# A change to a kernel

A Trainium2 kernel in raw Bass. Each change is traced through the code before it is run; then its result is given, and at the end why.

## The inputs

From the reference program:

~~~python
D_MODEL = 2048
BATCH = 1
SEQ = 256
DEPTH = 1
GRID_W = 64
CTX_LEN = 256
MIX_W = D_MODEL
GDN_W = MIX_W // 2
HYENA_W = MIX_W - GDN_W
GDN_HEADS = 8
GDN_HEAD_DIM = GDN_W // GDN_HEADS
GDN_CONV = 5
GDN_CHUNK = 64
HYENA_CONV = 3
HYENA_EMB = 33
HYENA_FILTER_W = 64
HYENA_DECAY_TARGET = 1e-2
HYENA_FAST_PCT = 0.3
HYENA_SLOW_PCT = 1.5
D_FF = ((8 * D_MODEL // 3 + 255) // 256) * 256
EPS = 1e-6
COL_K = 0
COL_V = COL_K + GDN_W
COL_Q = COL_V + GDN_W
COL_BETA = COL_Q + GDN_W
COL_Z = COL_BETA + 4 * GDN_HEADS
COL_HY = COL_Z + GDN_W
IN_COLS = COL_HY + 3 * HYENA_W
kernel_name = "hybrid_gdn_hyena_prefix_dit_block"
~~~

The reference program's inputs, by name, type and shape:

~~~text
x: float32 [1, 256, 2048]
c: float32 [1, 2048]
ctx: float32 [1, 256, 2048]
c_ctx: float32 [2048]
w_mod: float32 [1, 2048, 12288]
b_mod: float32 [1, 12288]
norm_pre_mix: float32 [1, 2048]
norm_post_mix: float32 [1, 2048]
norm_pre_ffn: float32 [1, 2048]
norm_post_ffn: float32 [1, 2048]
w_in: float32 [1, 2048, 7200]
conv_qkv: float32 [1, 5, 3072]
a_log: float32 [1, 2, 8]
dt_bias: float32 [1, 2, 8]
gdn_norm: float32 [1, 128]
conv_hy: float32 [1, 3, 3072]
conv_hy_b: float32 [1, 3072]
filt_w1: float32 [1, 33, 64]
filt_b1: float32 [1, 64]
filt_freq1: float32 [1, 64]
filt_w2: float32 [1, 64, 64]
filt_b2: float32 [1, 64]
filt_freq2: float32 [1, 64]
filt_w3: float32 [1, 64, 64]
filt_b3: float32 [1, 64]
filt_freq3: float32 [1, 64]
filt_w4: float32 [1, 64, 2048]
hyena_bias: float32 [1, 1024]
w_out: float32 [1, 2048, 2048]
w_gate: float32 [1, 2048, 5632]
w_up: float32 [1, 2048, 5632]
w_down: float32 [1, 5632, 2048]
~~~

## The kernel

This version passes the check below. Parts that the changes do not touch are left out, as marked.

~~~python
from contextlib import ExitStack
import numpy as np
import concourse.bass as bass
from concourse import mybir
F32 = mybir.dt.float32
F32R = mybir.dt.float32r
BF16 = mybir.dt.bfloat16
I32 = mybir.dt.int32
ALU = mybir.AluOpType
ACT = mybir.ActivationFunctionType
AXX = mybir.AxisListType.X
P = 128
D = 2048
KT_N = D // P
SEQ = 256
TOK = 512
CH = 128
NCHUNK = TOK // CH
HEADS = 8
HD = 128
HY_CH = 1024
FF = 5632
FF_T = FF // P
EPS = 1e-6
KW, HW_ = 5, 3
EMB = 33
FW = 64
PI_IN = float(np.nextafter(np.float32(np.pi), np.float32(0)))
TILE = 2048
ORDER = ((2, 3, 0, 1), (3, 2, 1, 0))
LEVELS = (1, 2, 4, 8, 16, 32, 64)
RAW_SLOTS, SPLIT_SLOTS = 3, 2
HEAD_TILES = 7
RAW_OF_HEAD = [0, 1, 2, 0, 1, 2, 1]
RAW_OF_4 = [0, 1, 2, 1]
class Phase:
    def __init__(self, name, n, iters, raw=None, split=None):
        self.name, self.n, self.iters = name, n, iters
        self.raw = raw or [j % RAW_SLOTS for j in range(n)]
        self.split = split or [j % SPLIT_SLOTS for j in range(n)]
class Stream:
    def __init__(self, phases):
        self.phases, base = {p.name: p for p in phases}, 0
        raw, split = [], []
        for p in phases:
            p.base = base
            raw += p.raw * p.iters
            split += p.split * p.iters
            base += p.n * p.iters
        self.raw, self.splits = raw, split
        self.total = base
    def tile(self, p, i, j):
        return p.base + p.n * i + j
    def gap(self, slots, t):
        return next((t - u for u in range(t - 1, -1, -1) if slots[u] == slots[t]), None)
    def free(self, slots, p, i, j):
        if isinstance(i, int):
            g = self.gap(slots, self.tile(p, i, j))
        else:
            g = min(self.gap(slots, self.tile(p, n, j)) for n in range(p.iters))
        return None if g is None else self.tile(p, i, j) - g + 1
    def plan(self):
        self.release = []
        for u in range(self.total):
            v = next((v for v in range(u - 1, -1, -1) if self.splits[v] == self.splits[u]), -1)
            self.release.append(max([v] + self.release[-1:]))
    def at(self, t):
        p = next(p for p in reversed(list(self.phases.values())) if t >= p.base)
        return p, (t - p.base) // p.n, (t - p.base) % p.n
    def refill(self, p, i, j):
        if isinstance(i, int):
            t = self.tile(p, i, j)
            return [self.at(u) for u in range(t + 1, min(t + 3, self.total)) if self.release[u] == t]
        found = None
        for n in range(p.iters - 1):
            t = self.tile(p, n, j)
            ahead = [u - t for u in range(t + 1, t + 3) if self.release[u] == t]
            if found is None:
                found = ahead
            if found != ahead:
                raise ValueError(f"{p.name}: tile {j} is followed by {found} and {ahead}")
        return [(p, i + (j + a) // p.n, (j + a) % p.n) for a in found]
    def landed(self, p, i, j):
        s = p.raw[j]
        before = sum(1 for t in range(p.base) if self.raw[t] == s)
        return 16 * (before + p.raw.count(s) * i + p.raw[:j + 1].count(s))
def levels_mask():
    i, j = np.arange(CH)[:, None], np.arange(CH)[None, :]
    return np.stack([((i // (2 * s)) == (j // (2 * s))) & ((i // s) % 2 == 1) & ((j // s) % 2 == 0) for s in LEVELS])
def host_constants():
# ... lines 91 to 98 left out
    C, S = np.cos(t * w), np.sin(t * w)
# ... lines 100 to 113 left out
def build(nc, A, out):
    ctx = ExitStack()
    with ctx:
        base0 = (nc.sbuf_base + 63) // 64 * 64
        KB = 1024
        def at(name, kb, shape, dt=F32):
            return nc.alloc_sbuf_tensor_at(name, shape, dt, offset=base0 + int(kb * KB))
        def sem(name):
            return ctx.enter_context(nc.semaphore(name))
# ... lines 123 to 133 left out
        modc = at("mod", 128, [P, 2, 96])
        bmod = at("bmod", 128.75, [P, 96])
# ... lines 136 to 138 left out
        cvec = at("c_vec", 130.5, [P, 3, 2 * KT_N])
# ... lines 140 to 161 left out
        att, qe, bS = ([at(f"{n}{d}", G0_ + 17 + q + 14 * d, [P, 2, P]) for d in range(2)]
                       for q, n in enumerate(("attn", "qe", "S")))
        xc = at("xc", 156, [P, KT_N, TOK])
        xsq = at("x_sq", 188, [P, 2, TOK])
        rr = at("rms", 192, [P, 3, TOK])
        rows = at("mod_rows", 198, [2, TOK])
        mraw = at("w_mod_raw", 0, [P, 8, TILE])
        mpiece = at("w_mod_piece", 201.0625, [P, 2, 512])
        macc = at("w_mod_sum", 205.0625, [P, 512])
        gb = at("gate_rows", 156, [P, 3, TOK])
        dft = at("dft", 32, [P, 4, 2, SEQ])
        kri = at("k_re_im", 40, [P, 2, 2, HY_CH])
        win = at("window", 56, [P, 2, HY_CH])
        filt = at("filt", 156, [P, 2, 2 * HY_CH])
        ab = at("taps_sum_diff", 172, [P, 2, 2, HY_CH])
        pp = at("prod", 188, [P, 2, 2, HY_CH])
        fm = at("filter_mlp", 188, [FW, 4, SEQ])
        fw = at("filter_w", 192, [FW, 3 * FW + 2 * HY_CH])
        hb0 = at("hy_bias", 202, [1, HY_CH])
        fv = at("filter_v", 201, [FW, 8])
        mh = at("mix_hi", 0, [P, KT_N, SEQ], F32R)
        ml = at("mix_lo", 16, [P, KT_N, SEQ], F32R)
        hyt = at("hy_products", 156, [P, 4, 512])
        yb = at("y_buf", 172, [P, HEADS, SEQ])
        xres = at("x_res", 32, [P, KT_N, SEQ])
        ot = at("proj_out", 48, [P, KT_N, SEQ])
        r2 = at("rms2", 164, [P, 3, SEQ])
        osq = at("o_sq", 167, [P, 2, SEQ])
        h2f = at("h2_unshifted", 170, [P, KT_N, SEQ])
        h2h = at("h2_hi", 0, [P, KT_N, SEQ], F32R)
        h2l = at("h2_lo", 16, [P, KT_N, SEQ], F32R)
        fhi = at("ff_hi", 131.75, [P, FF_T, SEQ], F32R)
        flo = (at("ff_lo_a", 48, [P, 12, SEQ], F32R), at("ff_lo_b", 175.75, [P, 32, SEQ], F32R))
# ... lines 195 to 201 left out
        G = [ctx.enter_context(nc.psum_tensor(f"g{i}", [P, 512], F32)) for i in range(6)]
        O = [ctx.enter_context(nc.psum_tensor(f"o{i}", [P, 512], F32)) for i in range(2)]
        GA = Phase("gates", 1, 1, [2], [1])
        H0, H = Phase("head0", 7, 1, RAW_OF_HEAD), Phase("heads", 7, 7, RAW_OF_HEAD)
        W0, W = Phase("out0", 2, 1), Phase("out", 2, 7)
        Fa0, Fa, Fb = Phase("ffa0", 4, 1, RAW_OF_4), Phase("ffa", 4, 5, RAW_OF_4), Phase("ffb", 4, 16, RAW_OF_4)
        DN = Phase("down", 8, 8)
        st = Stream([GA, H0, H, W0, W, Fa0, Fa, Fb, DN])
        st.plan()
        N_CONST, N_AUX = 10, 9
# ... lines 212 to 214 left out
        DNK = 11
# ... lines 216 to 222 left out
        mod_used, rows_out, rows_t, mod_cols = sem("mod_tile_used"), sem("mod_rows_out"), sem("mod_rows_t"), sem("mod_cols")
        piece_landed = [sem(f"mod_piece_landed{s}") for s in range(2)]
        piece_done, macc_used = (sem("mod_piece_done"), sem("mod_sum_used"))
        scal_ready, hx_ready, h_hi, h_lo = sem("scales_ready"), sem("h_ctx_scaled"), sem("h_hi_ready"), sem("h_lo_ready")
        gates_mm, gates_act, gates_dve, gates_t, gates_tab = (sem("gates_product"), sem("gates_act"), sem("gates_dve"),
# ... lines 228 to 234 left out
        dn_free, dn_sq, dn_sum, fin = sem("down_bank_free"), sem("down_sq"), sem("down_sq_used"), sem("result_ready")
        VS = ["hv", "zs", "norm", "bv", "dmax", "A", "B0f", "B0b", "attn", "z1", "B1f", "B1b"] + [
            x for l in range(1, 7) for x in ([f"B{l + 1}f", f"B{l + 1}b"] if l < 6 else ["ks"]) + [f"L{l}f", f"L{l}b"]] + [
                  f"{w}{n}{d}" for n in range(4) for w, ds_ in (("vt", "fb"), ("s", "fb")) for d in ds_ if not (w == "s" and n == 3)
              ] + ["osum", "o", "mix"]
        AS = ["tz", "ss", "kt", "exp"] + [f"X{l}{d}" for l in range(1, 7) for d in "fb"] + [
            f"vn{n}{d}" for n in range(4) for d in "fb"] + ["of", "os"]
        CS = ["ck", "k", "cv", "v", "cq", "q", "x1", "xv", "x0"]
        HOPS = 28
        PIECES = {**{s: (s - 1,) for s in range(1, 17)}, **{s: (2 * s - 20, 2 * s - 19) for s in range(18, 26)}}
        HOP_SLOT = (0, 3, 4, 6, 7, 8, 9, 10, 11, 12, 13, 14, 15, 16, 17, 18, 19, 19, 20, 20, 21, 21, 22, 22, 23, 23, 24, 27)
        VI, AI, CI = ({n: k for k, n in enumerate(x)} for x in (VS, AS, CS))
        def wait_conv(e, h, name):
            e.wait_ge(conv_st, h * len(CS) + (CI[name] + 1))
        def wait_dve(e, h, name):
            e.wait_ge(dve_st, h * len(VS) + (VI[name] + 1))
        def wait_act(e, h, name):
            e.wait_ge(act_st, h * len(AS) + (AI[name] + 1))
        def wait_hop(e, h, k):
            e.wait_ge(hop_done, h * HOPS + (k + 1))
        def bc(a, n=P):
            return a.unsqueeze(2).broadcast_to([a.shape[0], a.shape[1], n])
        def mid(a, m=NCHUNK):
            return a.unsqueeze(1).broadcast_to([a.shape[0], m, a.shape[1]])
        IDN, TRI, ONES = sq[:, 0], (sq[:, 1], sq[:, 2]), sq[:, 3]
        flat = lambda t: t[:].rearrange("p a b -> p (a b)")
        def newton(e, y, x, t):
            e.tensor_scalar(y.bitcast(I32), x.bitcast(I32), -0.5, float(0x5F3759DF), ALU.mult, ALU.add)
            e.drain()
            for _ in range(3):
                e.tensor_tensor(t, y, y, ALU.mult)
                e.drain()
                e.scalar_tensor_tensor(out=t, in0=t, scalar=-0.5, in1=x, op0=ALU.mult, op1=ALU.mult)
                e.drain()
                last = e.scalar_tensor_tensor(out=y, in0=t, scalar=1.5, in1=y, op0=ALU.add, op1=ALU.mult)
                e.drain()
            return last
        def split_hi(e, p, i, j):
            e.wait_ge(landed[p.raw[j]], st.landed(p, i, j))
            e.copy(whi[p.split[j]][:, :size(p)], raw[p.raw[j]][:, :size(p)]).then_inc(hi_ready, 1)
        def split_lo(e, p, i, j):
            e.wait_ge(hi_ready, st.tile(p, i, j) + 1)
            e.tensor_tensor(wlo[p.split[j]][:, :size(p)], raw[p.raw[j]][:, :size(p)],
                            whi[p.split[j]][:, :size(p)].bitcast(F32), ALU.subtract).then_inc(lo_ready, 1)
        def refill(e, split, p, i, j):
            e.wait_ge(w_used, st.tile(p, i, j) + 1)
            for u in st.refill(p, i, j):
                split(e, *u)
        def tile_done(e, p, i, j):
            e.wait_ge(w_used, st.tile(p, i, j) + 1)
        def tile_ready(e, p, i, j):
            e.wait_ge(hi_ready, st.tile(p, i, j) + 1)
            e.wait_ge(lo_ready, st.tile(p, i, j) + 1)
        def mm3(e, o, s, kk, xh, xl, first, last):
            a, b = whi[s][:, kk * P:(kk + 1) * P], wlo[s][:, kk * P:(kk + 1) * P]
            e.matmul(o, a, xh, start=first, stop=False)
            e.matmul(o, a, xl, start=False, stop=False)
            return e.matmul(o, b, xh, start=False, stop=last)
        block = ctx.enter_context(nc.Block())
        def mod_column_sum(pe, n, bank):
            pe.wait_ge(piece_done, 16 * n + 16)
            for b in range(4):
                last = pe.matmul(bank[:, SEQ + b:SEQ + b + 1], macc[:, b * P:(b + 1) * P], ONES[:, 0:1], start=True, stop=True)
            last.then_inc(macc_used, 1)
        def gdn_pe(pe, h, k):
            last = None
            both = ((0, "f"), (1, "b"))
            if k == 0:
                wait_conv(pe, h, "q")
                wait_dve(pe, h, "hv")
                for c in range(NCHUNK):
                    pe.transpose(G[0][:, c * P:(c + 1) * P], silu[0][:, c // 2, (c % 2) * P:(c % 2 + 1) * P], IDN)
# ... lines 307 to 310 left out
                for d in range(2):
                    for c in range(NCHUNK):
                        last = pe.matmul(G[3 + d][:, c * P:(c + 1) * P], gst[:, d, c:c + 1].broadcast_to([P, P]),
                                         TRI[d], start=True, stop=True)
            elif k == 1:
                wait_dve(pe, h, "norm")
# ... lines 317 to 332 left out
            elif k < 16:
                lv, second = 1 + (k - 4) // 2, (k - 4) % 2
                for d, n in both:
                    if not second:
                        wait_dve(pe, h, f"B{lv}{n}")
                        wait_dve(pe, h, f"L{lv - 1}{n}" if lv > 1 else "z1")
                        for c in range(NCHUNK):
                            last = pe.matmul(G[3 * d][:, c * P:(c + 1) * P], bB[d][:, c], bZ[d][:, c], start=True, stop=True)
# ... lines 341 to 346 left out
            elif k < 27:
                n, what = (0, k - 15) if k < 18 else (1 + (k - 18) // 3, (k - 18) % 3)
                for d, m in both:
                    c = ORDER[d][n]
                    if what == 0:
                        wait_dve(pe, h, f"s{n - 1}{m}")
                        last = pe.matmul(G[3 * d][:, P:2 * P], kT[:, c], bS[d][:, n % 2], start=True, stop=True)
                    elif what == 1:
                        wait_dve(pe, h, f"vt{n}{m}")
                        last = pe.matmul(G[3 * d][:, 0:P], bZ[d][:, c], bB[d][:, 0], start=True, stop=True)
                    else:
                        wait_act(pe, h, f"vn{n}{m}")
                        if c < 2:
                            oo = G[3 * d + 2][:, c * P:(c + 1) * P]
                            pe.matmul(oo, qe[d][:, c], bS[d][:, n % 2], start=True, stop=False)
                            last = pe.matmul(oo, att[d][:, c], bB[d][:, 1], start=False, stop=True)
                        if n < 3:
                            if n == 0:
                                wait_dve(pe, h, "ks")
                            last = pe.matmul(G[3 * d + 1][:, 0:P], bA[d][:, c], bB[d][:, 1], start=True, stop=True)
            else:
                wait_dve(pe, h, "o")
                for c in range(2):
                    last = pe.transpose(G[1][:, c * P:(c + 1) * P], bX[0][:, c], IDN)
            if k in (15, 27):
                mod_column_sum(pe, 2 * h + (k == 27), G[5] if k == 15 else G[1])
                pe.drain().then_inc(hop_done, 1)
            else:
                last.then_inc(hop_done, 1)
        def head_piece(pe, p, i, h, slot):
            j, q = slot // 4, slot % 4
            n = TOK if j < 2 else SEQ
            if q == 0:
                tile_ready(pe, p, i, j)
                first = isinstance(h, int) and h == 0
                if j == 0 and not first:
                    pe.wait_ge(evac, 8 * h - 1)
                elif j == 1 and not first:
                    pe.wait_ge(evac, 8 * h)
                elif j >= 2:
# ... lines 387 to 391 left out
        def head_pe(pe, p, i, h, g):
            for slot in range(28):
                if h is not None:
                    head_piece(pe, p, i, h, slot)
                if g is not None:
                    for k in range(HOPS):
                        if HOP_SLOT[k] == slot:
                            gdn_pe(pe, g, k)
            if h is not None:
                wait_conv(pe, h, "xv")
                pe.wait_ge(evac, 8 * h + 6)
                for t in range(2):
                    last = pe.transpose(O[1][:, t * P:(t + 1) * P], cx1[:, t * P:(t + 1) * P], IDN)
                last.then_inc(uh_t, 1)
        @block.tensor
        def _(pe):
# ... lines 408 to 420 left out
            def rows_to_columns(m):
                pe.wait_ge(rows_out, m + 1)
                if not (isinstance(m, int) and m == 0):
                    pe.wait_ge(mod_cols, m)
                for b in range(4):
                    last = pe.matmul(G[1][:, b * 2:(b + 1) * 2], rows[0:2, b * P:(b + 1) * P], IDN[0:2, 0:2], start=True, stop=True)
                last.then_inc(rows_t, 1)
# ... lines 428 to 430 left out
            for k in range(KT_N):
                pe.wait_ge(xsq_done, k + 1)
                pe.matmul(G[0][:, :TOK], ONES, xsq[:, k % 2], start=(k == 0), stop=(k == KT_N - 1)).then_inc(xsq_used, 1)
            with pe.Fori(0, 3) as i:
                for u in range(2):
                    chunk(2 * i + 2 + u, u, i + 1)
# ... lines 437 to 442 left out
            pe.wait_ge(gates_dve, 2)
            for c in range(NCHUNK):
                last = pe.transpose(G[0][:, c * 64:c * 64 + 48], gb[0:48, 0, c * P:(c + 1) * P], IDN[0:48, 0:48])
            last.then_inc(gates_t, 1)
            pe.wait_ge(gates_dve, 3)
            for d in range(2):
                pe.matmul(G[1][:, d * 32:(d + 1) * 32], TRI[d], gt[:, :, 8 * d:8 * d + 8], start=True, stop=True)
            pe.matmul(G[2][:, 0:64], ONES, gt[:, :, :], start=True, stop=True).then_inc(gates_t, 1)
            head_pe(pe, H0, 0, 0, None)
            with pe.Fori(0, H.iters - 1) as i:
                head_pe(pe, H, i, i + 1, i)
            head_pe(pe, H, H.iters - 1, HEADS - 1, HEADS - 2)
            head_pe(pe, None, None, None, HEADS - 1)
            pe.wait_ge(aux_in, 16 * N_AUX)
            pe.matmul(G[0][0:FW, 0:SEQ], fw[0:EMB, 0:FW], fm[0:EMB, 3], start=True, stop=True).then_inc(hyp, 1)
            for l in (1, 2):
                pe.wait_ge(hya, l)
                pe.matmul(G[0][0:FW, 0:SEQ], fw[:, l * FW:(l + 1) * FW], fm[:, 0], start=True, stop=True).then_inc(hyp, 1)
            pe.wait_ge(hya, 3)
            for t in range(2):
                for n in range(4):
# ... lines 464 to 466 left out
                    pe.matmul(b[:, :], fm[:, 0, t * P:(t + 1) * P], fw[:, 3 * FW + n * 512:3 * FW + (n + 1) * 512],
                              start=True, stop=True).then_inc(hyp, 1)
            pe.wait_ge(hyd, 12)
            for q in range(8):
# ... lines 471 to 477 left out
                last.then_inc(hyp, 1)
            pe.wait_ge(evac, 8 * HEADS)
            for q in range(4):
                ft, n = q // 2, q % 2
# ... lines 482 to 490 left out
            for m in range(HEADS):
# ... lines 492 to 494 left out
                for q in range(4):
                    part, ft = q // 2, q % 2
                    last = pe.matmul(b[:, 0:SEQ], pp[:, part, ft, m * P:(m + 1) * P], dft[:, 2 + part, ft],
                                     start=(q == 0), stop=(q == 3))
                last.then_inc(hyp, 1)
            pe.wait_ge(hyd, 25)
            def out_tiles(p, i, m0):
                for j in range(2):
                    tile_ready(pe, p, i, j)
                    pe.wait_ge(wo_free, m0 + 2 * i + j + 1)
                    for k in range(KT_N):
                        last = mm3(pe, O[j][:, :SEQ], p.split[j], k, mh[:, k], ml[:, k], k == 0, k == KT_N - 1)
                    last.then_inc(w_used, 1)
                    if j or not (isinstance(i, int) and m0 == 0):
                        sum_squares(m0 + 2 * i + j - 1, (j + 1) % 2, j == 1 and m0 == 0)
            def sum_squares(m, u, first, last=False):
                pe.wait_ge(wo_sq, m + 1)
                pe.matmul(G[0][:, :SEQ], ONES, osq[:, u], start=first, stop=last).then_inc(wo_sum, 1)
            out_tiles(W0, 0, 0)
            with pe.Fori(0, W.iters) as i:
                out_tiles(W, i, 2)
            sum_squares(KT_N - 1, 1, False, True)
            for k in range(KT_N):
                pe.wait_ge(s2_sq, k + 1)
                pe.matmul(G[1][:, :SEQ], ONES, osq[:, k % 2], start=(k == 0), stop=(k == KT_N - 1)).then_inc(s2_sum, 1)
            def ff_tiles(p, i, m0):
                for j in range(4):
                    tile_ready(pe, p, i, j)
                    b = (O[0], O[1], G[2], G[3])[j]
                    pe.wait_ge(ff_act, m0 + 2 * i + j // 2 + 1)
                    for k in range(KT_N):
                        if p is Fa0 and j == 0:
                            pe.wait_ge(h2_lo, k + 1)
                        last = mm3(pe, b[:, :SEQ], p.split[j], k, h2h[:, k], h2l[:, k], k == 0, k == KT_N - 1)
                    last.then_inc(w_used, 1)
            ff_tiles(Fa0, 0, 0)
            with pe.Fori(0, Fa.iters) as i:
                ff_tiles(Fa, i, 2)
            with pe.Fori(0, Fb.iters) as i:
                ff_tiles(Fb, i, 12)
            pe.wait_ge(ff_lo, FF_T)
            with pe.Fori(0, DN.iters) as i:
                for j in range(8):
                    tile_ready(pe, DN, i, j)
# ... lines 539 to 546 left out
            for k in range(KT_N):
                pe.wait_ge(dn_sq, k + 1)
                pe.matmul(G[0][:, :SEQ], ONES, osq2[:, k % 2], start=(k == 0), stop=(k == KT_N - 1)).then_inc(dn_sum, 1)
        def gdn_act(act, h, k):
            def done(ins, name):
                ins.then_inc(act_st, 1)
# ... lines 553 to 590 left out
        def _(act):
            act.dma_start(cvec[:, 0], A["c_t"]).then_inc(c_in, 16)
            act.dma_start(sq[:], A["c_sq"]).then_inc(c_in, 16)
            for k in range(0, KT_N, 4):
                act.dma_start(xc[:, k:k + 4], A["xc_t"][:, k:k + 4]).then_inc(x_in, 16)
            act.dma_start(levf[:], A["c_lev"]).then_inc(consts_in, 16)
            act.dma_start(vec[:], A["norms_t"]).then_inc(consts_in, 16)
            act.dma_start(bmod[:], A["b_mod_t"]).then_inc(consts_in, 16)
            act.dma_start(taps[:], A["conv_qkv_t"]).then_inc(consts_in, 16)
            act.dma_start(hytaps[:, :, 0:9], A["conv_hy_t"]).then_inc(consts_in, 16)
# ... lines 601 to 605 left out
            act.wait_ge(c_in, 32)
            act.activation(cvec[:, 1], cvec[:, 0], ACT.Tanh, scale=0.5).then_inc(cs_act, 1)
            def rows_evac(m, u, i):
                act.wait_ge(mod_used, 8 * i + 4 * u + 4)
                if not (isinstance(m, int) and m == 0):
                    act.wait_ge(rows_t, m)
                act.copy(rows[:], O[u][0:2, :]).then_inc(rows_out, 1)
# ... lines 613 to 663 left out
            def conv_tanh(h, j):
                wait_conv(act, h, ("ck", "cv", "cq")[j])
                n = silu[j].shape[1]
                act.activation(pre[:, 0:n, 2:2 + SEQ], silu[j][:], ACT.Tanh, scale=0.5).then_inc(tanh_st, 1)
            def head_act(p, i, h, g):
# ... lines 669 to 685 left out
                if h is not None:
                    act.wait_ge(uh_t, h + 1)
                    act.copy(utok[:, :, bass.ds(h * P, P)], O[1][:, 0:SEQ].rearrange("p (t n) -> p t n", t=2)).then_inc(evac, 1)
            head_act(H0, 0, 0, None)
            with act.Fori(0, H.iters - 1) as i:
# ... lines 691 to 701 left out
            act.wait_ge(hyd, 24)
            act.copy(mh[:, 8:16], yb[:]).then_inc(hya, 1)
            act.sem_inc(wo_free, 2)
            def out_act(p, i, m0):
                for j in range(2):
                    refill(act, split_hi, p, i, j)
                    m = m0 + 2 * i + j
                    act.copy(ot[:, bass.ds(m, 1), :], O[j][:, :SEQ].unsqueeze(1))
                    if m0:
                        act.wait_ge(wo_sum, m - 1)
                    act.activation(osq[:, j], O[j][:, :SEQ], ACT.Square).then_inc(wo_sq, 1)
                    act.sem_inc(wo_free, 1)
# ... lines 714 to 724 left out
            for k in range(KT_N):
                act.wait_ge(h2_f, k + 1)
                act.activation(h2h[:, k], h2f[:, k], ACT.Identity, bias=modc[:, 0, 48 + k:49 + k]).then_inc(h2_hi, 1)
            act.sem_inc(ff_act, 2)
            def ff_act_(p, i, m0):
                for u in range(2):
                    m = m0 + 2 * i + u
                    refill(act, split_hi, p, i, 2 * u)
                    act.activation(fs[:, u], (O[0], G[2])[u][:, :SEQ], ACT.Silu).then_inc(ff_silu, 1)
                    refill(act, split_hi, p, i, 2 * u + 1)
                    act.wait_ge(ff_act, m + 3)
                    act.copy(fhi[:, bass.ds(m, 1), :], fa[:, u:u + 1]).then_inc(ff_hi, 1)
            ff_act_(Fa0, 0, 0)
            for p, m0 in ((Fa, 2), (Fb, 12)):
# ... lines 739 to 742 left out
            def dn_act(i):
                for j in range(8):
                    refill(act, split_hi, DN, i, j)
                    if j % 4 == 3:
                        act.copy(dn[:, bass.ds(2 * i + j // 4, 1), :], O[j // 4][:, :SEQ].unsqueeze(1)).then_inc(dn_free, 1)
            with act.Fori(0, DN.iters - 1) as i:
                dn_act(i)
# ... lines 750 to 756 left out
        BETA, HALF_BETA, GCUM, NEG_BETA_EG, E_REM, E_LAST = range(6)
        mulv, addv, subv = ALU.mult, ALU.add, ALU.subtract
        def conv(e, dst, pre, taps_of, n, bias=None):
            w = dst.shape[-1]
            view = lambda t: pre[..., t:t + w]
            if bias is None:
                last = e.tensor_scalar(dst, view(0), taps_of(0), None, mulv)
            else:
                last = e.tensor_scalar(dst, view(0), taps_of(0), bias, mulv, addv)
            for t in range(1, n):
                e.drain()
                last = e.scalar_tensor_tensor(out=dst, in0=view(t), scalar=taps_of(t), in1=dst, op0=mulv, op1=addv)
            return last
        def two_seq(t):
            return t[:].rearrange("p (s c) n -> p s (c n)", s=2)
        def mod_piece(v, h, q):
            k = q % 16
            v.wait_ge(piece_landed[q % 2], 256 * h + 16 * (q // 2 + 1))
            c = cvec[:, 2, 2 * k:2 * k + 1]
            if k == 0:
                if q or not (isinstance(h, int) and h == 0):
                    v.wait_ge(macc_used, 2 * h + q // 16)
                v.tensor_scalar(macc[:], mpiece[:, q % 2], c, None, mulv).then_inc(piece_done, 1)
            else:
                v.drain()
                v.scalar_tensor_tensor(out=macc[:], in0=mpiece[:, q % 2], scalar=c, in1=macc[:], op0=mulv,
                                       op1=addv).then_inc(piece_done, 1)
        def modulation(v, n, bank):
            v.wait_ge(macc_used, n + 1)
            v.tensor_tensor(modc[:, 0, bass.ds(4 * n + 32, 4)], bank[:, SEQ:SEQ + 4], bmod[:, bass.ds(4 * n + 32, 4)], addv)
        def level_blocks(v, lv):
            for d in range(2):
                v.tensor_tensor(bB[d][:], bA[d][:], mid(lev[:, d, lv]), mulv).then_inc(dve_st, 1)
        def gdn_dve(v, h, k):
            def done(ins):
                ins.then_inc(dve_st, 1)
            both = ((0, "f"), (1, "b"))
            if k == -1:
                v.tensor_copy(hvv.rearrange("p t c d -> p (t c) d").unsqueeze(3),
                              tabs[:].rearrange("p t c (d h) -> p (t c) d h", d=2)[:, :, :, bass.ds(h, 1)])
                done(v.tensor_copy(gst[:].unsqueeze(3),
                                   gt[:].rearrange("p c (d h) -> p d c h", d=2)[:, :, :, bass.ds(h, 1)]))
                wait_act(v, h, "tz")
                done(v.scalar_tensor_tensor(out=zs[:], in0=zs[:], scalar=1.0, in1=zbuf[:], op0=addv, op1=mulv))
# ... lines 801 to 849 left out
            elif 4 < k < 16 and k % 2:
                lv = 1 + (k - 4) // 2
                if lv < 6:
                    wait_hop(v, h, k - 1)
                    level_blocks(v, lv + 1)
                else:
                    v.drain()
                    for d in range(2):
                        last = v.tensor_tensor(bA[d][:], ktok[:], bc(hvv[:, E_REM, :, d]), mulv)
                    done(last)
                wait_hop(v, h, k)
                for d, _ in both:
                    last = v.tensor_tensor(bZ[d][:], bZ[d][:], G[3 * d + 1][:, :].rearrange("p (c n) -> p c n", c=NCHUNK), subv)
                    if lv < 6:
                        last = v.tensor_tensor(bT[d][:], bT[d][:], G[3 * d + 2][:, :].rearrange("p (c n) -> p c n", c=NCHUNK), subv)
                    done(last)
                if lv == 6:
                    modulation(v, 2 * h, G[5])
                    for d, _ in both:
                        c = ORDER[d][0]
                        done(v.tensor_scalar(bB[d][:, 0], vtok[:, c], hvv[:, HALF_BETA, c, d:d + 1], None, mulv))
            elif k in (17, 20, 23):
                n = (k - 17) // 3
                wait_hop(v, h, k)
                for d, _ in both:
                    c = ORDER[d][n]
                    if n == 0:
                        done(v.tensor_copy(bS[d][:, 1], G[3 * d + 1][:, 0:P]))
                    else:
                        done(v.scalar_tensor_tensor(out=bS[d][:, (n + 1) % 2], in0=bS[d][:, n % 2],
                                                    scalar=hvv[:, E_LAST, c, d:d + 1], in1=G[3 * d + 1][:, 0:P],
# ... lines 881 to 900 left out
            elif k == 27:
                wait_hop(v, h, 27)
                done(v.scalar_tensor_tensor(out=mixf[:, bass.ds(h, 1), :], in0=G[1][:, 0:SEQ].unsqueeze(1), scalar=small[:, 3:4],
                                            in1=zs[:].unsqueeze(1), op0=mulv, op1=mulv))
        @block.vector
        def _(v):
            v.wait_ge(cs_act, 1)
            v.scalar_tensor_tensor(out=cvec[:, 2], in0=cvec[:, 1], scalar=1.0, in1=cvec[:, 0], op0=addv, op1=mulv)
            v.drain()
            v.tensor_scalar(cvec[:, 2], cvec[:, 2], 0.5, None, mulv).then_inc(cs_ready, 1)
            v.wait_ge(consts_in, 16 * N_CONST)
            v.tensor_copy(lev[:], levf[:])
            v.tensor_scalar(small[:, 3:4], small[:, 2:3], 0.5, None, mulv)
            def mod_columns(m):
                v.wait_ge(rows_t, m + 1)
                v.tensor_tensor(modc[:, :, bass.ds(4 * m, 4)], G[1][:, 0:8].rearrange("p (b q) -> p q b", q=2),
                                bmod[:, bass.ds(4 * m, 4)].unsqueeze(1).broadcast_to([P, 2, 4]), addv).then_inc(mod_cols, 1)
            mod_columns(0)
            v.wait_ge(xsq_used, KT_N)
            v.tensor_scalar(rr[:, 1], G[0][:, :], 1.0 / D, EPS, mulv, addv)
            v.drain()
            newton(v, rr[:, 0], rr[:, 1], rr[:, 2])
            for k in range(KT_N):
                v.tensor_tensor(xc[:, k], xc[:, k], rr[:, 0], mulv)
            with v.Fori(0, 7) as i:
                mod_columns(i + 1)
            split_lo(v, GA, 0, 0)
            split_lo(v, H0, 0, 0)
            v.drain()
            for s_ in range(2):
                last = v.scalar_tensor_tensor(out=scal[:, s_, 0], in0=modc[:, s_, 16:32], scalar=1.0, in1=vec[:, 0],
                                              op0=addv, op1=mulv)
            last.then_inc(scal_ready, 1)
            v.drain()
            for k in range(KT_N):
                v.tensor_scalar(xc[:, k, SEQ:TOK], xc[:, k, SEQ:TOK], scal[:, 1, 0, k:k + 1], modc[:, 1, k:k + 1],
                                mulv, addv).then_inc(hx_ready, 1)
            for k in range(KT_N):
# ... lines 939 to 966 left out
            def short_conv(h, j):
                v.wait_ge(evac, 8 * h + j + 1)
                if j < 3:
                    if j == 0:
                        v.tensor_copy(ct[:].unsqueeze(1), taps[:, bass.ds(h, 1), :])
                        v.drain()
                    n = silu[j].shape[1]
                    conv(v, silu[j][:], pre[:, 0:n], lambda t: ct[:, 5 * j + t:5 * j + t + 1], KW).then_inc(conv_st, 1)
                    return
                b = j - 4
                tap = lambda t: hct[:, b * 3 + t:b * 3 + t + 1]
                bias = hct[:, 9 + b:10 + b]
                src_ = pre[:, 0, 1:3 + SEQ]
                if j == 6:
                    conv(v, x0[:, bass.ds(h, 1), :], src_.unsqueeze(1), tap, HW_, bias).then_inc(conv_st, 1)
                elif j == 4:
                    v.tensor_copy(hct[:].unsqueeze(1), hytaps[:, bass.ds(h, 1), :])
                    v.drain()
                    if not (isinstance(h, int) and h == 0):
                        v.wait_ge(uh_t, h)
                    conv(v, cx1[:], src_, tap, HW_, bias).then_inc(conv_st, 1)
                else:
                    conv(v, cvh[:], src_, tap, HW_, bias)
                    v.drain()
                    v.tensor_tensor(cx1[:], cx1[:], cvh[:], mulv).then_inc(conv_st, 1)
                v.drain()
            def conv_silu(h, j):
                v.wait_ge(tanh_st, 3 * h + (j + 1))
                n = silu[j].shape[1]
                v.scalar_tensor_tensor(out=silu[j][:], in0=pre[:, 0:n, 2:2 + SEQ], scalar=1.0, in1=silu[j][:],
                                       op0=addv, op1=mulv).then_inc(conv_st, 1)
            def head_dve(p, i, h, g):
                for slot in range(28):
                    if g is not None:
                        if slot == 0:
                            gdn_dve(v, g, -1)
                        for k in range(HOPS):
                            if HOP_SLOT[k] == slot:
                                gdn_dve(v, g, k)
                        for q in PIECES.get(slot, ()):
                            mod_piece(v, g, q)
                        if slot == 27:
                            modulation(v, 2 * g + 1, G[1])
                    if h is not None and slot and slot % 4 == 0:
                        j = slot // 4 - 1
                        refill(v, split_lo, p, i, j)
                        if j != 3:
                            short_conv(h, j)
                    if h is not None and slot in (7, 11, 15):
                        conv_silu(h, slot // 4 - 1)
                if h is not None:
                    refill(v, split_lo, p, i, 6)
                    short_conv(h, 6)
                v.drain()
            head_dve(H0, 0, 0, None)
            with v.Fori(0, H.iters - 1) as i:
                head_dve(H, i, i + 1, i)
            head_dve(H, H.iters - 1, HEADS - 1, HEADS - 2)
            head_dve(None, None, None, HEADS - 1)
            c1 = 6.28125
            c2 = float(np.float32(round((2 * np.pi - c1) * 2 ** 20) / 2 ** 20))
            c3 = 2 * np.pi - c1 - c2
            for l in range(3):
                v.wait_ge(hyp, l + 1)
                if l:
# ... lines 1032 to 1057 left out
            for q in range(4):
# ... lines 1059 to 1066 left out
                v.drain()
                v.tensor_tensor(pp[:, 0, ft, n * 512:(n + 1) * 512], hyt[:, 0], hyt[:, 1], addv)
                v.tensor_tensor(pp[:, 1, ft, n * 512:(n + 1) * 512], hyt[:, 2], hyt[:, 3], subv).then_inc(hyd, 1)
                v.drain()
            v.wait_ge(hya, 12)
            v.tensor_tensor(ml[:, 0:8], mixf[:], mh[:, 0:8].bitcast(F32), subv)
            for m in range(HEADS):
                v.wait_ge(hyp, 24 + m)
                v.tensor_tensor(yb[:, m], G[m % 4][:, 0:SEQ], x0[:, m], mulv).then_inc(hyd, 1)
            v.drain()
            v.wait_ge(hya, 13)
            v.tensor_tensor(ml[:, 8:16], yb[:], mh[:, 8:16].bitcast(F32), subv).then_inc(hyd, 1)
            def out_dve(p, i):
                for j in range(2):
                    refill(v, split_lo, p, i, j)
            out_dve(W0, 0)
            with v.Fori(0, W.iters - 1) as i:
                out_dve(W, i)
            out_dve(W, W.iters - 1)
            v.tensor_tensor(scal2[:, 0], modc[:, 0, 32:48], vec[:, 1], mulv)
            v.scalar_tensor_tensor(out=scal2[:, 1], in0=modc[:, 0, 64:80], scalar=1.0, in1=vec[:, 2], op0=addv, op1=mulv)
            v.tensor_tensor(scal2[:, 2], modc[:, 0, 80:96], vec[:, 3], mulv)
            v.wait_ge(wo_sum, KT_N)
            v.tensor_scalar(r2[:, 1], G[0][:, :SEQ], 1.0 / D, EPS, mulv, addv)
            v.drain()
            newton(v, r2[:, 0], r2[:, 1], r2[:, 2])
            v.wait_ge(res_in, 16)
            rb = r2[:, 0].unsqueeze(1).broadcast_to([P, 4, SEQ])
# ... lines 1095 to 1113 left out
            def ff_dve(p, i, m0, lo, l0):
                for u in range(2):
                    m = m0 + 2 * i + u
                    refill(v, split_lo, p, i, 2 * u)
                    refill(v, split_lo, p, i, 2 * u + 1)
                    v.wait_ge(ff_silu, m + 1)
                    v.tensor_tensor(fa[:, u], (O[1], G[3])[u][:, :SEQ], fs[:, u], mulv).then_inc(ff_act, 1)
                    v.wait_ge(ff_hi, m + 1)
                    v.tensor_tensor(lo[:, bass.ds(m - l0, 1), :], fa[:, u:u + 1], fhi[:, bass.ds(m, 1), :].bitcast(F32),
                                    subv).then_inc(ff_lo, 1)
            ff_dve(Fa0, 0, 0, flo[0], 0)
            for p, m0, lo, l0 in ((Fa, 2, flo[0], 0), (Fb, 12, flo[1], 12)):
                with v.Fori(0, p.iters - 1) as i:
                    ff_dve(p, i, m0, lo, l0)
                ff_dve(p, p.iters - 1, m0, lo, l0)
            def dn_dve(i):
                for j in range(8):
                    refill(v, split_lo, DN, i, j)
            with v.Fori(0, DN.iters - 1) as i:
                dn_dve(i)
            dn_dve(DN.iters - 1)
            v.wait_ge(dn_sum, KT_N)
            v.tensor_scalar(r3[:, 1], G[0][:, :SEQ], 1.0 / D, EPS, mulv, addv)
            v.drain()
            newton(v, r3[:, 0], r3[:, 1], r3[:, 2])
            for k in range(0, KT_N, 4):
                v.tensor_tensor(dn[:, k:k + 4], dn[:, k:k + 4], r3[:, 0].unsqueeze(1).broadcast_to([P, 4, SEQ]), mulv)
            v.drain()
            for k in range(KT_N):
                v.scalar_tensor_tensor(out=res[:, k], in0=dn[:, k], scalar=scal2[:, 2, k:k + 1], in1=xres[:, k],
                                       op0=mulv, op1=addv).then_inc(fin, 1)
        def mod_pieces_load(g, h):
            for q in range(32):
                if q >= 2 or not (isinstance(h, int) and h == 0):
                    g.wait_ge(piece_done, 32 * h + (q - 1))
                g.dma_start(mpiece[:, q % 2], A["w_mod_t"][8 * h + 32 + q // 4][:, (q % 4) * 512:(q % 4 + 1) * 512]).then_inc(
                    piece_landed[q % 2], 16)
        @block.gpsimd
        def _(g):
            mod_pieces_load(g, 0)
            with g.Fori(0, HEADS - 1) as i:
                mod_pieces_load(g, i + 1)
        @block.sync
        def _(sp):
            def load(p, i, j):
                n = st.free(st.raw, p, i, j)
                if n is not None:
                    sp.wait_ge(lo_ready, n)
                a, off = src[p.name]
                idx = off + p.n * i + j
                sp.dma_start(raw[p.raw[j]][:, :size(p)], a[idx]).then_inc(landed[p.raw[j]], 16)
            def stream(p):
                if p.iters <= 2:
                    for i in range(p.iters):
                        for j in range(p.n):
                            load(p, i, j)
                else:
                    with sp.Fori(0, p.iters) as i:
                        for j in range(p.n):
                            load(p, i, j)
            def mod_load(i, s, first):
                if not first:
                    sp.wait_ge(mod_used, 8 * i + s - 7)
                sp.dma_start(mraw[:, s], A["w_mod_t"][8 * i + s]).then_inc(mod_landed[s], 16)
            for s in range(8):
                mod_load(0, s, True)
            with sp.Fori(0, 3) as i:
                for s in range(8):
                    mod_load(i + 1, s, False)
            for p in (GA, H0, H, W0):
                stream(p)
            tile_done(sp, H, 6, 6)
            sp.dma_start(dft[:], A["c_dft"]).then_inc(aux_in, 16)
            sp.dma_start(win[:], A["c_win"]).then_inc(aux_in, 16)
            wait_dve(sp, HEADS - 1, "mix")
            sp.dma_start(fw[0:EMB, 0:FW], A["filt_w1"]).then_inc(aux_in, 16)
            sp.dma_start(fw[:, FW:2 * FW], A["filt_w2"]).then_inc(aux_in, 16)
            sp.dma_start(fw[:, 2 * FW:3 * FW], A["filt_w3"]).then_inc(aux_in, 16)
            sp.dma_start(fw[:, 3 * FW:3 * FW + 2 * HY_CH], A["filt_w4"]).then_inc(aux_in, 16)
            sp.dma_start(fv[:], A["filt_v"]).then_inc(aux_in, 16)
            sp.dma_start(fm[0:EMB, 3], A["c_pos"]).then_inc(aux_in, 16)
            sp.dma_start(hb0[:], A["hyena_bias"]).then_inc(aux_in, 16)
            sp.wait_ge(hyd, 24)
            sp.dma_start(xres[:], A["xres_t"]).then_inc(res_in, 16)
            stream(W)
            for p in (Fa0, Fa, Fb, DN):
                stream(p)
            for m in range(KT_N):
                sp.wait_ge(fin, m + 1)
                sp.dma_start(out[m], res[:, m]).then_inc(stored, 16)
            sp.wait_ge(stored, 16 * KT_N)
# ... lines 1205 to 1210 left out
    def blocks(w):
        k, n = w.shape
        return c(w.reshape(k // P, P, n // P, P).transpose(2, 1, 0, 3).reshape(n // P, P, k))
# ... lines 1214 to 1252 left out
def kernel(**inputs):
    import concourse.bacc as bacc
    from concourse.bass_utils import run_bass_kernel_spmd
    arrays = layouts(inputs)
    nc = bacc.Bacc("TRN2", target_bir_lowering=False, num_devices=1)
    aps = {n: nc.dram_tensor(f"in_{n}", a.shape, mybir.dt.from_np(a.dtype), kind="ExternalInput").ap()
           for n, a in arrays.items()}
    out = nc.dram_tensor("out_0", (KT_N, P, SEQ), F32, kind="ExternalOutput").ap()
    build(nc, aps, out)
    r = run_bass_kernel_spmd(nc, [{f"in_{n}": a for n, a in arrays.items()}], core_ids=[0])
    o = r.results[0]["out_0"]
    return np.ascontiguousarray(o.transpose(2, 0, 1).reshape(1, SEQ, D))
~~~

## The check

Each version is built for the chip and then run in the instruction-level simulator with its race detector on. The run must end, and the outputs must be finite and agree with the reference within bounds. A version can fail by a data race, a semaphore race, a deadlock, NaN or inf, wrong values, a read of memory that it has not written, or a refusal by the build. The simulator fills memory that was never written with NaN and refuses most reads of bytes that still belong to an earlier tile. The race detector takes semaphore waits and drains, with what follows from them, as order. Queue order serves between TensorE's matmuls and transposes, except in the row-tile case below; on another engine it does not order a compute instruction's write after an earlier compute instruction's read, whatever the distance. It also counts as data races, when nothing orders them, two engines on one PSUM bank and 32-partition quadrant, reads included; two matmuls from different row tiles of one tiling mode into one bank and quadrant; and two Pool instructions in which different Q7 cores both read or both write the same 16 partitions, the cores being counted from each operand's start partition. A wait on an engine's compute instruction covers its earlier compute instructions. Most reads of SBUF or PSUM bytes last written under another tensor's name are refused, padding included.

## Change 1, to the kernel above

~~~diff
--- before.py
+++ after.py
@@ -168,21 +168,23 @@
         mraw = at("w_mod_raw", 0, [P, 8, TILE])
         mpiece = at("w_mod_piece", 201.0625, [P, 2, 512])
         macc = at("w_mod_sum", 205.0625, [P, 512])
+        macc_a = at("w_mod_sum_a", 132, [P, 4, 512])
+        macc_c = at("w_mod_sum_c", 188, [P, 4, 512])
         gb = at("gate_rows", 156, [P, 3, TOK])
         dft = at("dft", 32, [P, 4, 2, SEQ])
         kri = at("k_re_im", 40, [P, 2, 2, HY_CH])
         win = at("window", 56, [P, 2, HY_CH])
         filt = at("filt", 156, [P, 2, 2 * HY_CH])
         ab = at("taps_sum_diff", 172, [P, 2, 2, HY_CH])
-        pp = at("prod", 188, [P, 2, 2, HY_CH])
+        pp = at("prod", 172, [P, 2, 2, HY_CH])
         fm = at("filter_mlp", 188, [FW, 4, SEQ])
         fw = at("filter_w", 192, [FW, 3 * FW + 2 * HY_CH])
-        hb0 = at("hy_bias", 202, [1, HY_CH])
+        hb0 = at("hy_bias", 40, [1, HY_CH])
         fv = at("filter_v", 201, [FW, 8])
         mh = at("mix_hi", 0, [P, KT_N, SEQ], F32R)
         ml = at("mix_lo", 16, [P, KT_N, SEQ], F32R)
         hyt = at("hy_products", 156, [P, 4, 512])
-        yb = at("y_buf", 172, [P, HEADS, SEQ])
+        yb = at("y_buf", 164, [P, HEADS, SEQ])
         xres = at("x_res", 32, [P, KT_N, SEQ])
         ot = at("proj_out", 48, [P, KT_N, SEQ])
         r2 = at("rms2", 164, [P, 3, SEQ])
@@ -241,7 +243,7 @@
             f"vn{n}{d}" for n in range(4) for d in "fb"] + ["of", "os"]
         CS = ["ck", "k", "cv", "v", "cq", "q", "x1", "xv", "x0"]
         HOPS = 28
-        PIECES = {**{s: (s - 1,) for s in range(1, 17)}, **{s: (2 * s - 20, 2 * s - 19) for s in range(18, 26)}}
+        PIECES = (1, 2, 3, 5, 6, 9, 10, 13, 14, 17, 18, 19, 21, 22, 23, 25)
         HOP_SLOT = (0, 3, 4, 6, 7, 8, 9, 10, 11, 12, 13, 14, 15, 16, 17, 18, 19, 19, 20, 20, 21, 21, 22, 22, 23, 23, 24, 27)
         VI, AI, CI = ({n: k for k, n in enumerate(x)} for x in (VS, AS, CS))
         def wait_conv(e, h, name):
@@ -291,10 +293,11 @@
             e.matmul(o, a, xl, start=False, stop=False)
             return e.matmul(o, b, xh, start=False, stop=last)
         block = ctx.enter_context(nc.Block())
-        def mod_column_sum(pe, n, bank):
+        def mod_column_sum(pe, n, sums, bank):
             pe.wait_ge(piece_done, 16 * n + 16)
-            for b in range(4):
-                last = pe.matmul(bank[:, SEQ + b:SEQ + b + 1], macc[:, b * P:(b + 1) * P], ONES[:, 0:1], start=True, stop=True)
+            for b in range(4 * len(sums)):
+                last = pe.matmul(bank[:, SEQ + b:SEQ + b + 1], sums[b // 4][:, b % 4 * P:(b % 4 + 1) * P], ONES[:, 0:1],
+                                 start=True, stop=True)
             last.then_inc(macc_used, 1)
         def gdn_pe(pe, h, k):
             last = None
@@ -368,8 +371,8 @@
                 wait_dve(pe, h, "o")
                 for c in range(2):
                     last = pe.transpose(G[1][:, c * P:(c + 1) * P], bX[0][:, c], IDN)
-            if k in (15, 27):
-                mod_column_sum(pe, 2 * h + (k == 27), G[5] if k == 15 else G[1])
+            if k == 27:
+                mod_column_sum(pe, h + 4, [macc], G[1])
                 pe.drain().then_inc(hop_done, 1)
             else:
                 last.then_inc(hop_done, 1)
@@ -449,6 +452,7 @@
                 pe.matmul(G[1][:, d * 32:(d + 1) * 32], TRI[d], gt[:, :, 8 * d:8 * d + 8], start=True, stop=True)
             pe.matmul(G[2][:, 0:64], ONES, gt[:, :, :], start=True, stop=True).then_inc(gates_t, 1)
             head_pe(pe, H0, 0, 0, None)
+            mod_column_sum(pe, 3, [macc_a[:, n] for n in range(4)], G[5])
             with pe.Fori(0, H.iters - 1) as i:
                 head_pe(pe, H, i, i + 1, i)
             head_pe(pe, H, H.iters - 1, HEADS - 1, HEADS - 2)
@@ -514,6 +518,7 @@
             with pe.Fori(0, W.iters) as i:
                 out_tiles(W, i, 2)
             sum_squares(KT_N - 1, 1, False, True)
+            mod_column_sum(pe, 15, [macc_c[:, n] for n in range(4)], G[2])
             for k in range(KT_N):
                 pe.wait_ge(s2_sq, k + 1)
                 pe.matmul(G[1][:, :SEQ], ONES, osq[:, k % 2], start=(k == 0), stop=(k == KT_N - 1)).then_inc(s2_sum, 1)
@@ -769,21 +774,19 @@
             return last
         def two_seq(t):
             return t[:].rearrange("p (s c) n -> p s (c n)", s=2)
-        def mod_piece(v, h, q):
-            k = q % 16
-            v.wait_ge(piece_landed[q % 2], 256 * h + 16 * (q // 2 + 1))
-            c = cvec[:, 2, 2 * k:2 * k + 1]
-            if k == 0:
-                if q or not (isinstance(h, int) and h == 0):
-                    v.wait_ge(macc_used, 2 * h + q // 16)
-                v.tensor_scalar(macc[:], mpiece[:, q % 2], c, None, mulv).then_inc(piece_done, 1)
+        def mod_piece(v, n, q, acc):
+            v.wait_ge(piece_landed[q % 2], 128 * n + 16 * (q // 2 + 1))
+            c = cvec[:, 2, 2 * q:2 * q + 1]
+            if q == 0:
+                v.tensor_scalar(acc, mpiece[:, q % 2], c, None, mulv).then_inc(piece_done, 1)
             else:
                 v.drain()
-                v.scalar_tensor_tensor(out=macc[:], in0=mpiece[:, q % 2], scalar=c, in1=macc[:], op0=mulv,
+                v.scalar_tensor_tensor(out=acc, in0=mpiece[:, q % 2], scalar=c, in1=acc, op0=mulv,
                                        op1=addv).then_inc(piece_done, 1)
-        def modulation(v, n, bank):
-            v.wait_ge(macc_used, n + 1)
-            v.tensor_tensor(modc[:, 0, bass.ds(4 * n + 32, 4)], bank[:, SEQ:SEQ + 4], bmod[:, bass.ds(4 * n + 32, 4)], addv)
+        def modulation(v, n, chunks, count, bank):
+            v.wait_ge(macc_used, count)
+            w = 4 * chunks
+            v.tensor_tensor(modc[:, 0, bass.ds(4 * n + 32, w)], bank[:, SEQ:SEQ + w], bmod[:, bass.ds(4 * n + 32, w)], addv)
         def level_blocks(v, lv):
             for d in range(2):
                 v.tensor_tensor(bB[d][:], bA[d][:], mid(lev[:, d, lv]), mulv).then_inc(dve_st, 1)
@@ -864,7 +867,6 @@
                         last = v.tensor_tensor(bT[d][:], bT[d][:], G[3 * d + 2][:, :].rearrange("p (c n) -> p c n", c=NCHUNK), subv)
                     done(last)
                 if lv == 6:
-                    modulation(v, 2 * h, G[5])
                     for d, _ in both:
                         c = ORDER[d][0]
                         done(v.tensor_scalar(bB[d][:, 0], vtok[:, c], hvv[:, HALF_BETA, c, d:d + 1], None, mulv))
@@ -922,8 +924,14 @@
             newton(v, rr[:, 0], rr[:, 1], rr[:, 2])
             for k in range(KT_N):
                 v.tensor_tensor(xc[:, k], xc[:, k], rr[:, 0], mulv)
-            with v.Fori(0, 7) as i:
-                mod_columns(i + 1)
+            v.drain()
+            with v.Fori(0, 2) as i:
+                for q in range(16):
+                    if q % 8 == 0:
+                        mod_columns(2 * i + (1 + q // 8))
+                    mod_piece(v, i, q, macc_a[:, bass.ds(i, 1), :].rearrange("p a n -> p (a n)"))
+            for m in range(5, 8):
+                mod_columns(m)
             split_lo(v, GA, 0, 0)
             split_lo(v, H0, 0, 0)
             v.drain()
@@ -1003,10 +1011,16 @@
                         for k in range(HOPS):
                             if HOP_SLOT[k] == slot:
                                 gdn_dve(v, g, k)
-                        for q in PIECES.get(slot, ()):
-                            mod_piece(v, g, q)
+                        if slot in PIECES:
+                            q = PIECES.index(slot)
+                            if q == 0:
+                                v.wait_ge(macc_used, g + 1)
+                            mod_piece(v, g + 4, q, macc[:])
                         if slot == 27:
-                            modulation(v, 2 * g + 1, G[1])
+                            modulation(v, g + 4, 1, g + 2, G[1])
+                    else:
+                        for q in ((2 * slot, 2 * slot + 1) if slot < 4 else (slot + 4,)):
+                            mod_piece(v, 2 + q // 16, q % 16, macc_a[:, 2 + q // 16])
                     if h is not None and slot and slot % 4 == 0:
                         j = slot // 4 - 1
                         refill(v, split_lo, p, i, j)
@@ -1019,6 +1033,7 @@
                     short_conv(h, 6)
                 v.drain()
             head_dve(H0, 0, 0, None)
+            modulation(v, 0, 4, 1, G[5])
             with v.Fori(0, H.iters - 1) as i:
                 head_dve(H, i, i + 1, i)
             head_dve(H, H.iters - 1, HEADS - 1, HEADS - 2)
@@ -1076,13 +1091,17 @@
             v.drain()
             v.wait_ge(hya, 13)
             v.tensor_tensor(ml[:, 8:16], yb[:], mh[:, 8:16].bitcast(F32), subv).then_inc(hyd, 1)
-            def out_dve(p, i):
+            def out_dve(p, i, n):
                 for j in range(2):
                     refill(v, split_lo, p, i, j)
-            out_dve(W0, 0)
-            with v.Fori(0, W.iters - 1) as i:
-                out_dve(W, i)
-            out_dve(W, W.iters - 1)
+                    for q in range(4 * j, 4 * j + 4):
+                        mod_piece(v, 12 + n // 2, 8 * (n % 2) + q, macc_c[:, n // 2])
+            out_dve(W0, 0, 0)
+            for i in range(W.iters):
+                out_dve(W, i, i + 1)
+            v.drain()
+            modulation(v, 12, 4, 10, G[2])
+            v.drain()
             v.tensor_tensor(scal2[:, 0], modc[:, 0, 32:48], vec[:, 1], mulv)
             v.scalar_tensor_tensor(out=scal2[:, 1], in0=modc[:, 0, 64:80], scalar=1.0, in1=vec[:, 2], op0=addv, op1=mulv)
             v.tensor_tensor(scal2[:, 2], modc[:, 0, 80:96], vec[:, 3], mulv)
@@ -1142,16 +1161,16 @@
             for k in range(KT_N):
                 v.scalar_tensor_tensor(out=res[:, k], in0=dn[:, k], scalar=scal2[:, 2, k:k + 1], in1=xres[:, k],
                                        op0=mulv, op1=addv).then_inc(fin, 1)
-        def mod_pieces_load(g, h):
-            for q in range(32):
-                if q >= 2 or not (isinstance(h, int) and h == 0):
-                    g.wait_ge(piece_done, 32 * h + (q - 1))
-                g.dma_start(mpiece[:, q % 2], A["w_mod_t"][8 * h + 32 + q // 4][:, (q % 4) * 512:(q % 4 + 1) * 512]).then_inc(
+        def mod_pieces_load(g, n):
+            for q in range(16):
+                if q >= 2 or not isinstance(n, int):
+                    g.wait_ge(piece_done, 16 * n + (q - 1))
+                g.dma_start(mpiece[:, q % 2], A["w_mod_t"][4 * n + 32 + q // 4][:, (q % 4) * 512:(q % 4 + 1) * 512]).then_inc(
                     piece_landed[q % 2], 16)
         @block.gpsimd
         def _(g):
             mod_pieces_load(g, 0)
-            with g.Fori(0, HEADS - 1) as i:
+            with g.Fori(0, 15) as i:
                 mod_pieces_load(g, i + 1)
         @block.sync
         def _(sp):
~~~

### Trace

1. The diff, hunk by hunk.
 - Layout: `macc_a` at 132 and `macc_c` at 188 are added. `pp` moves 188→172, `hb0` 202→40, `yb` 172→164.
 - `PIECES` becomes a 16-entry slot tuple.
 - `mod_column_sum` takes a list of sums. Hop 15 loses its sum. New sums follow H0 (G[5]) and the out tiles (G[2]).
 - `mod_piece` and `modulation` are renumbered by chunk.
 - Vector: a two-trip loop mixes `mod_columns` with pieces, then come a branch for `g is None`, an unrolled out phase and added drains.
 - `mod_pieces_load` goes chunk by chunk, 16 in all.

2. Sizes. `macc_a` takes 4·512·4 = 8 KiB, 132..140. `macc_c` takes 188..196. `pp` is 16 KiB, 172..188. `hb0` is 40..44, `yb` 164..172. `mpiece` stays at 201.0625..205.0625 and `macc` ends at 207.0625. `fv` is 32 bytes at 201 and ends at 201.03125, below `mpiece`. The old `pp` (188..204) and `hb0` (202..206) crossed `mpiece`, which now stays live through the filter phase. Both have left it.

3. Do the chunks add up? The Vector loop does chunks 0 and 1. In H0, slots 0..3 give q=0..7 and slots 4..27 give q=8..31, so chunks 2 and 3. Heads 0..7 do chunks 4..11. The out phase has n=0..7 with 8 pieces each, `12 + n // 2`, so chunks 12..15. That is 256 pieces. Pool loads chunk 0 and then i+1 = 1..15, also 256. The tensor index `4*n+32+q//4` runs 32..95, and `modc` columns 32+4n cover 32..95. The counts agree.

4. Piece semaphores. The wait is `128 * n + 16 * (q // 2 + 1)`. For n=0, q=0 it is 16 on slot 0. For n=5, q=9 it is 720, and piece 89 is slot 1's 45th load, 45·16 = 720. The last, n=15, q=15, is 2048 = 128·16. Can two loads in flight share one slot's semaphore? Pool waits `16 * n + (q - 1)`: piece t waits for t−1 done pieces, so piece t−2 has been read. There is only one load per slot in flight.

5. `macc_used`. Tensor gives 1 after H0, g+2 after head g (9 after head 7), and 10 after the out phase. Vector waits 1, then g+1 before overwriting `macc`, then g+2, then 10. Tensor's `piece_done` waits are 64, 16(h+4)+16 (80 for head 0, 192 for head 7) and 256, which match the pieces issued. One engine increments each counter.

6. Can the new waits close a cycle? After H0 Tensor waits for 64 pieces. Vector's H0 needs landed pieces, H0 tiles and evacuations, whose Tensor work precedes the sum. Piece 16 of a head is at slot 25, and the Tensor sum is at hop 27. In the out phase Vector splits the next tile before its pieces, and Tensor needs 256 only after all out tiles. In the opening loop pieces depend only on Pool, and columns 1..4 then 5..7 come in rising order. No cycle.

7. Same-engine hazards. Each accumulating piece has `v.drain()` first. The q=0 piece has none. In the opening loop and H0 it writes a fresh row of `macc_a`. In head g≥1 the overwrite of `macc` follows `macc_used`, which Tensor raised after waiting for the previous piece 15, so the earlier Vector read is ordered. `cvec[:, 2]` was written before several drains.

8. G[5] after H0: sixteen one-column matmuls write columns 256..271 with `start=True`. The Trainium skill's PSUM page says that such a start clears bits and not data, so earlier columns survive. Vector reads them after `macc_used` 1. Can head 0's products hit G[5] during that read? `gdn_pe` hop 0 waits `hv`, which Vector issues after `modulation`. That wait covers the read.

9. G[2] after the out tiles: Vector's earlier `yb` reads precede `hyd` 25, which Tensor waited on. The next writer is `ff_tiles` j=2, behind `h2_lo` waits that come from Vector after its modulation read. Closed.

10. `macc_a` at 132..140: who else has these bytes? The declarations of `mixf`, `x0`, `utok` and `levf` are left out. Printed buffers leave about 24 KiB from 132 to 156 below `xc`, enough for three 8 KiB arrays that live across heads. Over `mixf` the choice is safe, since `mixf` is first written at hop 27 of head 0, after `modulation(v, 0, 4, 1, G[5])`. Over `x0` or `utok`, H0 writes would destroy it. The added `v.drain()` before the loop would also order an earlier Vector read of a staging buffer there. The printed lines show no overlap that fails; this stays a residual risk.

11. `pp` over `ab` (172..188). Tensor reads `ab` in the `range(8)` products, then makes the four transforms. `hyp` counts 3+8+8+4 = 23, which fits Vector's later `24 + m`. The product waits are in left-out lines, but products need those transforms, and Tensor completes in order, so the `ab` reads are covered. Vector's own `ab` writes lie before drains.

12. `yb` at 164..172 now overlaps `r2` (164..167), `osq` (167..169) and the start of `h2f`. Does Scalar's first `osq` write race with its own copy out of `yb`, or with Vector's `ml` read? The copy raises `hya` 13, Vector waits 13 and raises `hyd` 25, Tensor waits 25 and raises `w_used`, and Scalar's `refill` waits on that. Both reads are ordered. The `r2` write comes after many drains. The earlier `filt` use of these bytes ended before `hyd` 12.

13. `hb0` at 40..44 shares bytes with `kri`. Its DMA follows `tile_done(sp, H, 6, 6)` and the `mix` wait, so the head phase is over. `kri` is produced after Tensor's `hyd` 12 wait. A [1, HY_CH] bias belongs to the tap stage before that, though its reader is left out. `xres` arrives after `hyd` 24.

14. `macc_c` at 188..196 lies over `fm` and `fw`. Their matmuls end before `hyp` 11, while the first piece of chunk 12 comes after Vector's `hyp` 31 wait. All four rows get a q=0 write at n=0,2,4,6 before they are accumulated. `flo[1]` (175.75..207.75) is written much later, after `macc_used` 10 and the last piece. `modulation` is bracketed by drains before `scal2` reads `modc`.

15. Legality: the dynamic slice `macc_a[:, bass.ds(i, 1), :]` merges a size-1 dim into a unit-step row, a contiguous view. `sums[b // 4]` is a two-dim view, and fp32 matmul operands from SBUF are as before. With an integer `i`, `refill` uses the exact branch and crosses to `Fa0` correctly.

16. Weighing: counts, waits and bank uses all close. The riskiest new access is the H0-time accumulation in `macc_a` at 132, whose neighbours are partly unseen. Of the visible ones it is `osq` over `yb`, closed by `pe.wait_ge(hyd, 25)` and `w_used`. The forecast is a pass.

Verdict before the run: it passes the check (chance of passing: 82 in 100).

### Result

The version passed the check.

## Why change 1 passed

A near version failed with a data race:

~~~text
RaceCondition: Single-core race (core 0)
WRITE(prod_122) without proper synchronization with prior op WRITE(w_mod_piece_112) that updates mod_piece_landed0 to 1552, but this WRITE only waited on mod_piece_landed0 >= 1536. The prior op is SDMA packets on SWDGE queue 0 (qPoolDynamic) engines 0,1,2,3,4,5,6,7,8,9,10,11,12,13,14,15 (#192 on engine 0).
[cut]
~~~

From that version to this one:

~~~diff
--- before.py
+++ after.py
@@ -177,5 +177,5 @@
         filt = at("filt", 156, [P, 2, 2 * HY_CH])
         ab = at("taps_sum_diff", 172, [P, 2, 2, HY_CH])
-        pp = at("prod", 188, [P, 2, 2, HY_CH])
+        pp = at("prod", 172, [P, 2, 2, HY_CH])
         fm = at("filter_mlp", 188, [FW, 4, SEQ])
         fw = at("filter_w", 192, [FW, 3 * FW + 2 * HY_CH])
@@ -185,5 +185,5 @@
         ml = at("mix_lo", 16, [P, KT_N, SEQ], F32R)
         hyt = at("hy_products", 156, [P, 4, 512])
-        yb = at("y_buf", 172, [P, HEADS, SEQ])
+        yb = at("y_buf", 164, [P, HEADS, SEQ])
         xres = at("x_res", 32, [P, KT_N, SEQ])
         ot = at("proj_out", 48, [P, KT_N, SEQ])
~~~

The easiest place to break is the double buffer `mpiece`, at 201.0625 to 205.0625 KiB. Before the change all 256 pieces were consumed within the eight heads, so `pp` could reuse those bytes afterwards. Now the heads end at chunk 11, 192 pieces. Pool's wait `16 * n + (q - 1)` for piece 192 is 191, so pieces 192 and 193 are fetched around the end of the last head. They stay unread until the out phase.

The line that keeps this right is `pp = at("prod", 172, [P, 2, 2, HY_CH])`, which covers 172 to 188.

In the near version `pp` covered 188 to 204 and crossed `mpiece`. Its message names `prod` against a write of `w_mod_piece` that raises `mod_piece_landed0` to 1552 = 97·16. That is the 97th even load, piece 192. The `prod` write had only 1536 = 96·16 behind it, piece 190. The deciding rule, from the message, is that a write must be ordered after the earlier DMA write to the same bytes; here the `prod` write had no wait covering it.

`yb` moves too: at 172 to 180 it would lie over the new `pp`, which Tensor still reads for later `m` while Vector writes `yb` (not run). At 164 to 172 it sits between `hyt` and `pp`.

On a chip. No chip run of this version is shown, and a pass in the simulator leaves that open.

The trace in hindsight. The forecast was right. Step 2 decided it: it gives the old `pp` as 188..204, crossing `mpiece`, which "now stays live through the filter phase". It did not work out that pieces 192 and 193 are the ones in flight, nor why `yb` had to leave 172. 

Step 10 rested on left-out declarations and guessed what lies at 132 to 156. Steps 11 to 13 rested partly on left-out lines: the products that read `ab`, the last use of `filt`, and the reader of `hb0`. The pass settles these doubts for the checker only.

To carry over. When work fed by a prefetching DMA is moved to a later phase, compute which loads the issuer's wait lets go early, and check every buffer that overlays the landing area between that point and their use. When one overlay is moved, check its new bytes against buffers still in use beside it.
